# A change to a kernel

A Trainium2 kernel in raw Bass for eight cores. Each change is traced through the code before it is run; then its result is given, and at the end why.

## The inputs

From the reference program:

~~~python
D_MODEL = 1024
BATCH = 8
SEQ = 4096
DEPTH = 1
RET_HEADS = 8
RET_DK = 128
RET_DV = 256
RET_CHUNK = 128
ROPE_BASE = 10000.0
CONV_CH = D_MODEL
CONV_WIDTH = 31
D_FF = 2816
LN_EPS = 1e-5
QK_W = RET_HEADS * RET_DK
V_W = RET_HEADS * RET_DV
SPLIT_POINTS = tuple(int(p) for p in np.cumsum([QK_W, QK_W, V_W, V_W, CONV_CH, CONV_CH, D_MODEL]))
IN_W = 2 * QK_W + 2 * V_W + 2 * CONV_CH + 2 * D_MODEL
def setup_inputs(seed: int = 0) -> dict:
    key = jax.random.key(seed)
    ks = jax.random.split(key, 24)
    beta = (8.0 * DEPTH) ** -0.25
    L = DEPTH
    def nrm(k, shape, scale):
        return jax.random.normal(k, shape, jnp.float32) * scale
    def gain(k, shape):
        return 1.0 + 0.02 * jax.random.normal(k, shape, jnp.float32)
    return {
        "x": jax.random.normal(ks[0], (BATCH, SEQ, D_MODEL), jnp.float32),
        "ffn1_w_gate": nrm(ks[1], (L, D_MODEL, D_FF), D_MODEL ** -0.5),
        "ffn1_w_up": nrm(ks[2], (L, D_MODEL, D_FF), D_MODEL ** -0.5),
        "ffn1_w_down": nrm(ks[3], (L, D_FF, D_MODEL), beta * D_FF ** -0.5),
        "ln1_g": gain(ks[4], (L, D_MODEL)),
        "ln1_b": nrm(ks[5], (L, D_MODEL), 0.02),
        "w_in": nrm(ks[6], (L, D_MODEL, IN_W), D_MODEL ** -0.5),
        "b_in": nrm(ks[7], (L, IN_W), 0.02),
        "ret_gn_g": gain(ks[8], (L, V_W)),
        "conv_k": nrm(ks[9], (L, CONV_WIDTH, 1, CONV_CH), CONV_WIDTH ** -0.5),
        "conv_b": nrm(ks[10], (L, CONV_CH), 0.02),
        "conv_ln_g": gain(ks[11], (L, CONV_CH)),
        "conv_ln_b": nrm(ks[12], (L, CONV_CH), 0.02),
        "w_ret_o": nrm(ks[13], (L, V_W, D_MODEL), beta * V_W ** -0.5),
        "w_conv_o": nrm(ks[14], (L, CONV_CH, D_MODEL), beta * CONV_CH ** -0.5),
        "w_out": nrm(ks[15], (L, D_MODEL, D_MODEL), beta * D_MODEL ** -0.5),
        "ln2_g": gain(ks[16], (L, D_MODEL)),
        "ln2_b": nrm(ks[17], (L, D_MODEL), 0.02),
        "ffn2_w_gate": nrm(ks[18], (L, D_MODEL, D_FF), D_MODEL ** -0.5),
        "ffn2_w_up": nrm(ks[19], (L, D_MODEL, D_FF), D_MODEL ** -0.5),
        "ffn2_w_down": nrm(ks[20], (L, D_FF, D_MODEL), beta * D_FF ** -0.5),
        "ln3_g": gain(ks[21], (L, D_MODEL)),
        "ln3_b": nrm(ks[22], (L, D_MODEL), 0.02),
    }
~~~

## The kernel

This version passes the check below. Parts that the changes do not touch are left out, as marked.

~~~python
from contextlib import ExitStack
import numpy as np
import concourse.bass as bass
import concourse.mybir as mybir
from concourse.bass_utils import run_bass_kernel_spmd
F32 = mybir.dt.float32
BF16 = mybir.dt.bfloat16
AF = mybir.ActivationFunctionType
ALU = mybir.AluOpType
P = 128
D = 1024
SEQ = 4096
TT = 512
NT = SEQ // TT
DFF = 2816
NFC = DFF // P
H = 8
DV = 256
# ... lines 19 to 26 left out
NR = 3
NSH = 3
UPAD = 32
UW = UPAD + SEQ
SHW = TT + 28
# ... lines 32 to 39 left out
NCV = _c
# ... lines 41 to 54 left out
def _ffn_pieces(wg, wu, wd):
    ps = [np.concatenate([_blk(wg, i * P), _blk(wu, i * P)], 1) for i in range(NFC)]
    dn = np.concatenate([_blk(wd, oc * P) for oc in range(8)], 1)
    return ps + [dn[:, i * PC:(i + 1) * PC] for i in range(11)]
def _build_wall(inp):
# ... lines 60 to 64 left out
    wco, wro, wo = inp["w_conv_o"][0], inp["w_ret_o"][0], inp["w_out"][0]
    ps = _ffn_pieces(inp["ffn1_w_gate"][0], inp["ffn1_w_up"][0], inp["ffn1_w_down"][0])
# ... lines 67 to 81 left out
def _build_consts(inp):
    cv = np.zeros((P, NCV), np.float32)
# ... lines 84 to 125 left out
class Sem:
# ... lines 127 to 130 left out
        self.at = {}
# ... lines 132 to 134 left out
    def up(self, inst, key, by=1):
        self.n += by
        self.at[key] = self.n
        inst.then_inc(self.s, by)
    def __getitem__(self, key):
        return self.at.get(key, 1)
JOB = [("1", 6), ("1", 7)] + [("2", i) for i in range(NT - 2)]
def ln_of(f):
    return ("1" if f[0] == "1" else "3", f[1])
def ln_steps(ln):
    return ([("ls1", ln)] + [("lsub", ln, j) for j in range(4)] + [("ls2", ln)] + [("lmul", ln, j) for j in range(4)]
            + [("lno", ln, kc) for kc in range(8)])
def spread(main, side, first, count):
    out = []
    put = 0
    for i, m in enumerate(main):
        out.append(m)
        upto = len(side) * max(0, min(count, i - first + 1)) // count
# ... lines 153 to 158 stand in the diff
        out.append(("dn", f, oc))
        if oc > 0:
            out.append(("st", ln_of(f), oc - 1))
    return out
def head_steps(t, h):
    if h + 1 < H:
        return [("sc", t, h), ("q", t, h + 1), ("F",), ("ds", t, h), ("k", t, h + 1), ("F",), ("gg", t, h + 1, 0), ("o", t, h),
                ("gg", t, h + 1, 1), ("nm", t, h), ("v", t, h + 1), ("F",), ("rt", t, h), ("F",)]
    return [("sc", t, h), ("F",), ("ds", t, h), ("F",), ("o", t, h), ("nm", t, h), ("F",), ("rt", t, h), ("F",)]
def conv_steps(t, cc):
    out = [("cv", t, cc)]
    if cc + NSH < 8:
        out.append(("ush", t, cc + NSH))
    if cc > 0:
        out.append(("st", ("c", t), cc - 1))
    return out
def heads_with(t, f):
    units = [(16, [("gu", f, fc)]) for fc in range(NFC)]
    units += [(NFC, [("dn", f, oc)] + ([("st", ln_of(f), oc - 1)] if oc else [])) for oc in range(8)]
    out = []
# ... lines 179 to 187 stand in the diff
            if h < 2:
                out += conv_steps(t, conv)
                conv += 1
            due += 10 if h < 2 else 17 if h + 1 < H else 27
# ... lines 192 to 195 left out
        out += tags
    return out
def steps():
# ... lines 199 to 240 stand in the diff
              + [("w", PB[n] + h) for h in range(H) for n in ("qk", "gg", "v")]
              + [("w", PB["mg"] + i) for i in range(8)] + [("w", PB["co"] + i) for i in range(4)]
              + [("w", PB["ro"] + i) for i in range(8)] + [("w", PB["wo"] + i) for i in range(4)]
              + [("w", PB["F2"] + i) for i in range(NFP)])
NCS = 16
def casts_at(step):
    kind = step[0]
    if kind == "gu" and step[1][0] == "1" and step[1][1] < 6:
        t, fc = step[1][1], step[2]
        if t < 3:
            return 1 if t == 2 and fc >= 8 and fc % 4 == 0 else 0
        return 1 if t == 3 else 0
    if kind == "dn" and step[1][0] == "1" and step[1][1] < 6:
        return 1 if step[2] % 2 == 0 else 0
    if kind in ("sc", "ds", "o") and step[1] < 2:
# ... lines 256 to 262 stand in the diff
            + ["xb%d" % i for i in range(3)] + ["w%d" % i for i in range(NS1)] + ["f%d" % i for i in range(NS1)] + ["b%d" % i for i in range(NS1)]
            + ["c%d" % i for i in range(NCS)] + ["us%d" % i for i in range(NSH)] + ["sh%d" % i for i in range(NSH)]
            + ["cw"])}
# ... lines 266 to 271 left out
def slots_of(n):
    slot, count, before = [], [], []
    latest, times = {}, {}
    for g in range(n):
        s = g % NS1 if g < 2 * NFP else (g - 2 * NFP + 6) % NS2
        slot.append(s)
        times[s, g < NFP] = times.get((s, g < NFP), 0) + 1
        count.append(times[s, g < NFP])
        before.append(latest.get(s))
        latest[s] = g
    return slot, count, before
def _emit(sems, dmas, tables, dry):
# ... lines 284 to 295 left out
    udram = nc.dram_tensor("udram", [8, P, UW], BF16).ap()
    hb = nc.dram_tensor("hb", [NT, P, 8, TT], BF16).ap()
    hr = nc.dram_tensor("hr", [NT, P, 8, TT], F32).ap()
    hb2 = nc.dram_tensor("hb2", [NT, P, 8, TT], BF16).ap()
    hr2 = nc.dram_tensor("hr2", [NT, P, 8, TT], F32).ap()
    freed, bank_of, use_of = tables["freed"], tables["bank_of"], tables["use_of"]
    done_at, first_at, order = tables["done_at"], tables["first_at"], tables["order"]
    seq = steps()
# ... lines 304 to 306 left out
    with es:
        def sb(name, shape, dt):
            return es.enter_context(nc.sbuf_tensor(name, shape, dt))
        cv = sb("cv", [P, NCV], F32)
        ident = sb("ident", [P, P], BF16)
        ones = sb("ones", [P, P], BF16)
        bvb = sb("bvb", [1, 2048], BF16)
        mask = sb("mskb", [P, P], F32)
        mean = sb("mean", [P, TT], F32)
        var = sb("var", [P, TT], F32)
# ... lines 317 to 324 stand in the diff
        ve = sb("ve", [P, 4], F32)
# ... lines 326 to 333 stand in the diff
                v = v.bitcast(BF16)
            return v.rearrange("p (a b) -> p a b", b=b)
        ring = at(0, 12288, BF16, PC)
        sgate = at(8192, 4096)
        xb = [at(12288 + 2048 * j, 2048) for j in range(3)]
        xbf, xbf2 = xb[0], xb[1]
# ... lines 340 to 345 stand in the diff
        act3 = [at(28672 + 5632 * j, 5632) for j in range(3)]
        merged = at(28672, 2048)
        sh = at(34304, 3240, BF16, 4 * SHW)
        ust = at(37544, 768)
        qk = at(38312, 1024)
# ... lines 351 to 365 stand in the diff
        d_xb = [dmas["xb%d" % i] for i in range(3)]
        d_w = [dmas["w%d" % i] for i in range(NS1)]
        d_f = [dmas["f%d" % i] for i in range(NS1)]
        d_b = [dmas["b%d" % i] for i in range(NS1)]
        d_c = [dmas["c%d" % i] for i in range(NCS)]
        d_us = [dmas["us%d" % i] for i in range(NSH)]
        d_sh = [dmas["sh%d" % i] for i in range(NSH)]
        d_cw = dmas["cw"]
        def cvc(name, i=0):
            return cv[:, CV[name] + i:CV[name] + i + 1]
        def bank(name):
            return ps[:, bank_of.get(name, 0), :]
        def bank16(name):
            return ps[:, bank_of.get(name, 0), :].bitcast(BF16)
        def phase1(f):
            return f[0] == "1" and f[1] < 6
        def resid(f):
            kind, t = f
            if kind == "2":
                return res
            if kind == "c":
                return acc
            if kind == "3":
                return res if t == 7 else acc
            return (acc, res)[t % 2] if t < 6 else acc
        def ffn_resid(f):
            return resid(ln_of(f))
# ... lines 393 to 402 stand in the diff
                uses = [0]
                held = {}
                now = [0]
                def take(name):
                    u = uses[0]
                    uses[0] += 1
                    if dry:
                        order.append(name)
                        bank_of[name] = u % NB
                    if u >= NB:
                        by, value = freed.get(order[u - NB], (s_aev, 1))
                        e.wait_ge(by.s, value)
                    return u % NB
                def piece(inst, i):
                    if (inst, i) not in held:
                        g = len(held)
                        held[inst, i] = g
                        if dry:
                            first_at.setdefault(now[0], []).append(g)
# ... lines 422 to 440 left out
                def gu(f, fc):
                    inst, base, src, _ = ffn_of(f)
                    if fc == 0 and phase1(f):
                        e.wait_ge(d_xb[f[1] % 3].s, 16 * (f[1] // 3 + 1))
                    elif fc == 0 and f[0] == "1":
                        e.wait_ge(d_xc.s, d_xc[f])
                    elif fc == 0:
                        e.wait_ge(d_x2.s, d_x2[f])
                    g = piece(inst, base + fc)
                    dense(("g", f, fc), wv(g, 0, 8, P), src)
                    dense(("u", f, fc), wv(g, 1024, 8, P), src)
                    used(g, ("u", f, fc))
                def dn(f, oc):
                    inst, base, _, act = ffn_of(f)
                    if oc == 0:
                        e.wait_ge(s_un.s, s_un[f, NFC - 1])
                    name = ("d", f, oc)
                    b = take(name)
                    for fc in range(NFC):
                        i, r = divmod(oc * NFC + fc, 16)
                        g = piece(inst, base + NFC + i)
                        mm = e.matmul(ps[:, b, :], lhsT=ring[:, slot_of[g], r * P:(r + 1) * P], rhs=act[:, fc, :],
# ... lines 463 to 478 stand in the diff
                    g = piece(t, PB["glu"] + cc)
                    dense(("ga", t, cc), wv(g, 0, 8, P), xbf)
                    dense(("gb", t, cc), wv(g, 1024, 8, P), xbf)
                    used(g, ("gb", t, cc))
                def conv(t, cc):
                    n = 8 * t + cc
                    e.wait_ge(d_sh[n % NSH].s, 64 * (n // NSH + 1))
                    if cc == 0:
                        e.wait_ge(d_cw.s, 32 * (t + 1))
                    taps = cw[:, cc, :] if cc < 7 else cw7[:, 0, :]
                    b = take(("cv", t, cc))
                    v = sh[:, n % NSH, :].rearrange("p (g w) -> p g w", w=SHW)
                    for m in range(8):
                        for g in range(4):
                            o = (g * 8 + m) * 32
                            inst = e.matmul(ps[32 * g:32 * g + 32, b, :], lhsT=taps[:, o:o + 32], rhs=v[:, g, 4 * m:4 * m + TT],
                                            start=(m == 0), stop=(m == 7))
                    s_grp.up(inst, ("cv", t, cc))
# ... lines 497 to 520 left out
                def scores(t, h):
                    q, k = 2 * (h % 2), 2 * (h % 2) + 1
                    e.wait_ge(s_qadd.s, s_qadd[t, h])
                    e.wait_ge(s_kadd.s, s_kadd[t, h])
# ... lines 525 to 534 left out
                def dstate(t, h):
                    e.wait_ge(s_kzb.s, s_kzb[t, h])
                    e.wait_ge(s_aev.s, s_aev["v", t, h, 1])
# ... lines 538 to 558 left out
                def rtrans(t, h):
                    b = take(("rt", t, h))
                    for c in range(4):
                        e.wait_ge(s_aev.s, s_aev["o", t, h, c])
# ... lines 563 to 571 left out
                def co(t, oc):
                    g = piece(t, PB["co"] + oc // 2)
                    if oc == 0:
                        e.wait_ge(s_lno.s, s_lno[("c", t), 7])
# ... lines 576 to 583 left out
                def wo(t, oc):
                    if oc == 1:
                        return
                    if oc > 1:
                        g = piece(t, PB["wo"] + oc // 2)
                        dense(("wo", t, oc), wv(g, 1024 * (oc % 2), 8, P), merged)
                        used(g, ("wo", t, oc))
                        return
                    g = piece(t, PB["wo"])
                    b = [take(("wo", t, 0)), take(("wo", t, 1))]
                    e.wait_ge(s_mrg.s, s_mrg[t, 6])
                    for j in range(2):
                        w = wv(g, 1024 * j, 8, P)
                        for k in range(7):
                            e.matmul(ps[:, b[j], :], lhsT=w[:, k, :], rhs=merged[:, k, :], start=(k == 0), stop=False)
                    e.wait_ge(s_mrg.s, s_mrg[t, 7])
                    for j in range(2):
                        w = wv(g, 1024 * j, 8, P)
                        s_grp.up(e.matmul(ps[:, b[j], :], lhsT=w[:, 7, :], rhs=merged[:, 7, :], start=False, stop=True), ("wo", t, j))
                    used(g, ("wo", t, 1))
                e.wait_ge(s_init.s, s_init["ones"])
                for i, step in enumerate(seq):
                    now[0] = i
                    kind, a = step[0], step[1:]
                    if kind == "gu":
# ... lines 609 to 616 stand in the diff
                        conv(*a)
                    elif kind in ("q", "k"):
                        qk_proj(*a, "qk".index(kind))
                    elif kind == "gg":
# ... lines 621 to 623 left out
                    elif kind == "sc":
                        scores(*a)
                    elif kind == "ds":
# ... lines 627 to 631 left out
                    elif kind == "gt":
# ... lines 633 to 637 left out
                    elif kind == "wo":
                        wo(*a)
            @block.scalar
            def _(e):
                def evac(name, out, in_, func, **kw):
                    e.wait_ge(s_grp.s, s_grp[name])
# ... lines 644 to 653 stand in the diff
                    name = ("g", f, fc)
                    evac(name, sgt[:, n % NSG, :], bank(name), AF.Silu)
                def dn(f, oc):
                    e.wait_ge(s_dev.s, s_dev["d", f, oc])
                    square(ln_of(f), ffn_resid(f)[:, oc, :], oc)
                def ls1(ln):
                    e.wait_ge(s_stat.s, s_stat[ln, 7])
                    if ln_no[ln] > 0:
                        e.wait_ge(s_mul.s, s_mul[lns[ln_no[ln] - 1], 3])
                    s_msq.up(e.activation(out=msq[:], in_=ps[:, 6, :], func=AF.Square, scale=1.0 / D), ln)
                    s_mean.up(e.activation(out=mean[:], in_=ps[:, 6, :], func=AF.Copy, scale=1.0 / D), ln)
                def ls2(ln):
                    e.wait_ge(s_var.s, s_var[ln])
                    s_std.up(e.activation(out=var[:], in_=var[:], func=AF.Sqrt, bias=cvc("eps")), ln)
                def lno(ln, kc):
                    kind, t = ln
                    src = resid(ln)[:, kc, :]
                    if kind == "3":
                        return
                    e.wait_ge(s_mul.s, s_mul[ln, kc // 2])
                    if kind == "1" and t >= 6:
                        if kc == 0:
                            e.wait_ge(s_grp.s, s_grp["u", ln, NFC - 1])
                        s_lno.up(e.activation(out=xbf2[:, kc, :], in_=src, func=AF.Identity, bias=cvc("ln1_b", kc),
                                              scale=cvc("ln1_g", kc)), (ln, kc))
                        if kc == 7:
                            e.wait_ge(s_lno.s, s_lno[ln, 7])
# ... lines 681 to 684 left out
                    if kc == 0 and kind == "2":
                        e.wait_ge(s_grp.s, s_grp["co", t, 7])
# ... lines 687 to 692 left out
                    if kc == 7:
                        e.wait_ge(s_lno.s, s_lno[ln, 7])
                        d_hb.up(e.dma_start(out=(hb if kind == "1" else hb2)[t], in_=usbf[:]), ln, 16)
                def glu(t, cc):
                    if cc >= 2:
                        e.wait_ge(s_dev.s, s_dev["gb", t, cc - 2])
# ... lines 699 to 704 left out
                def conv(t, cc):
                    if cc == 0:
                        e.wait_ge(d_sa.s, d_sa[("1", 4) if t == 0 else ln_of(JOB[t - 1])])
                    name = ("cv", t, cc)
                    evac(name, acc[:, cc, :], bank(name), AF.Identity, bias=cvc("conv_b", cc), scale=0.5)
                    e.wait_ge(s_aev.s, s_aev[name])
                    square(("c", t), acc[:, cc, :], cc)
# ... lines 712 to 719 left out
                def scores(t, h):
                    if (t, h) == (0, 0):
                        e.wait_ge(s_init.s, s_init["z"])
                    else:
                        e.wait_ge(s_grp.s, s_grp[("o", t, h - 1, 1) if h else ("o", t - 1, 7, 1)])
# ... lines 725 to 728 left out
                    e.wait_ge(s_grp.s, s_grp[name])
# ... lines 730 to 734 left out
                def norm(t, h):
                    e.wait_ge(s_nmr.s, s_nmr[t, h])
                    if (t, h) != (0, 0):
                        e.wait_ge(s_grp.s, s_grp[("rt", t, h - 1) if h else ("rt", t - 1, 7)])
# ... lines 739 to 742 left out
                def gates(t, oc):
                    if oc >= 2:
                        e.wait_ge(s_mrg.s, s_mrg[t, oc - 2])
                    elif oc == 0:
                        e.wait_ge(s_qadd.s, s_qadd[t, 7])
                        e.wait_ge(s_kadd.s, s_kadd[t, 7])
# ... lines 749 to 752 left out
                def wo(t, oc):
                    e.wait_ge(s_dev.s, s_dev["wo", t, oc])
# ... lines 755 to 758 left out
                for step in seq:
# ... lines 760 to 771 left out
                    elif kind == "glu":
                        glu(*a)
                    elif kind == "cv":
                        conv(*a)
# ... lines 776 to 779 left out
                    elif kind == "sc":
                        scores(*a)
                    elif kind == "ds":
# ... lines 783 to 785 left out
                    elif kind == "gt":
                        gates(*a)
                    elif kind == "wo":
                        wo(*a)
                e.wait_ge(d_hb.s, d_hb.n)
                e.wait_ge(d_hx.s, d_hx.n)
            @block.vector
            def _(e):
# ... lines 794 to 804 stand in the diff
                    e.wait_ge(s_aev.s, s_aev["g", f, fc])
                    e.wait_ge(s_grp.s, s_grp[name])
                    s_un.up(e.scalar_tensor_tensor(out=act[:, fc, :], in0=sgt[:, n % NSG, :], scalar=0.5, in1=bank(name),
                                                   op0=ALU.mult, op1=ALU.mult), (f, fc))
# ... lines 809 to 815 stand in the diff
                    elif oc == 0:
                        by = d_la if R is acc else d_ls
                        e.wait_ge(by.s, by[f])
                    e.wait_ge(s_grp.s, s_grp[name])
                    if f[0] == "1":
                        done(e.scalar_tensor_tensor(out=R[:, oc, :], in0=R[:, oc, :], scalar=ALPHA, in1=bank(name),
# ... lines 822 to 829 stand in the diff
                    if ln_no[ln] > 0:
                        e.wait_ge(s_rstd.s, s_rstd[lns[ln_no[ln] - 1]])
                    s_var.up(e.scalar_tensor_tensor(out=var[:], in0=ps[:, 7, :], scalar=1.0 / D, in1=msq[:],
                                                    op0=ALU.mult, op1=ALU.subtract), ln)
                def lsub(ln, j):
                    v = resid(ln)[:, 2 * j:2 * j + 2, :]
# ... lines 836 to 841 stand in the diff
                    s_rstd.up(e.reciprocal(out=rstd[:], in_=var[:]), ln)
                def lmul(ln, j):
                    v = resid(ln)[:, 2 * j:2 * j + 2, :]
                    e.wait_ge(s_rstd.s, s_rstd[ln])
                    e.wait_ge(s_sub.s, s_sub[ln, j])
                    s_mul.up(e.tensor_tensor(out=v, in0=v, in1=rstd[:].unsqueeze(1).to_broadcast([P, 2, TT]), op=ALU.mult), (ln, j))
                def glu(t, cc):
                    n = 8 * t + cc
                    name = ("gb", t, cc)
                    e.wait_ge(s_aev.s, s_aev[name])
                    if n >= NSH:
# ... lines 853 to 861 stand in the diff
                    ta, tb = 2 * n, 2 * n + 1
                    if h == 0 and n == 0:
                        e.wait_ge(d_cst.s, 16 * (t + 1))
                        e.wait_ge(s_dev.s, s_dev["gb", t, 7])
                    e.wait_ge(s_grp.s, s_grp[name])
                    pv = bank(name)
                    if h > 0:
                        e.wait_ge((s_qadd, s_kadd)[n].s, (s_qadd, s_kadd)[n][t, h - 1])
                    e.scalar_tensor_tensor(out=tmp[:, ta, :], in0=pv, scalar=cvc(bn, h), in1=cst[:, 0, :], op0=ALU.add, op1=ALU.mult)
                    e.scalar_tensor_tensor(out=tmp[0:64, tb, :], in0=pv[64:128, :], scalar=cv[0:64, CV[bp] + h:CV[bp] + h + 1],
                                           in1=cst[0:64, 1, :], op0=ALU.add, op1=ALU.mult)
                    done(e.scalar_tensor_tensor(out=tmp[64:128, tb, :], in0=pv[0:64, :], scalar=cv[64:128, CV[bp] + h:CV[bp] + h + 1],
                                                in1=cst[64:128, 1, :], op0=ALU.add, op1=ALU.mult), name)
                def scores(t, h):
                    name = ("sc", t, h)
                    if (t, h) == (0, 0):
                        e.wait_ge(d_mask.s, 16)
                    e.wait_ge(s_grp.s, s_grp[name])
                    s_scb.up(e.tensor_tensor(out=scb[:], in0=bank(name).rearrange("p (c i) -> p c i", i=P),
                                             in1=mask[:].unsqueeze(1).to_broadcast([P, 4, P]), op=ALU.mult), (t, h))
                    freed[name] = (s_scb, s_scb.n)
                def dstate(t, h):
                    if (t, h) == (0, 0):
                        e.wait_ge(s_init.s, s_init["z"])
                    else:
                        e.wait_ge(s_sbf.s, s_sbf[(t, h - 1) if h else (t - 1, 7)])
                    for c in range(4):
                        name = ("ds", t, h, c // 2)
                        if c % 2 == 0:
                            e.wait_ge(s_grp.s, s_grp[name])
# ... lines 892 to 900 left out
                def outp(t, h):
                    for c in range(4):
                        name = ("o", t, h, c // 2)
                        if c % 2 == 0:
                            e.wait_ge(s_grp.s, s_grp[name])
# ... lines 906 to 911 left out
                def norm(t, h):
                    e.wait_ge(s_rs.s, s_rs[t, h])
                    s_nmr.up(e.scalar_tensor_tensor(out=nmr[:], in0=mv[:, :, 0], scalar=-1.0, in1=rs[:], op0=ALU.mult, op1=ALU.mult), (t, h))
                def rgate(t, h):
                    name = ("rt", t, h)
                    e.wait_ge(s_grp.s, s_grp[name])
                    for eb in range(2):
                        ec = 2 * h + eb
                        e.wait_ge(s_aev.s, s_aev["gg", t, h, eb])
                        s_gate.up(e.scalar_tensor_tensor(out=sgate[:, ec, :], in0=bank16(name)[:, eb * TT:(eb + 1) * TT],
                                                         scalar=cvc("gn_g", ec), in1=sgate[:, ec, :], op0=ALU.mult, op1=ALU.mult), (t, ec))
                    freed[name] = (s_gate, s_gate.n)
                def merge(kind, t, oc):
                    name = (kind, t, oc)
                    i = 2 * (oc % 2) + (1 if kind == "co" else 0)
                    e.wait_ge(s_aev.s, s_aev["gc" if kind == "co" else "gr", t, oc])
                    e.wait_ge(s_grp.s, s_grp[name])
                    done(e.scalar_tensor_tensor(out=tmp[:, i, :], in0=tmp[:, i, :], scalar=1.0, in1=bank(name),
                                                op0=ALU.add, op1=ALU.mult), name)
                def wo(t, oc):
                    name = ("wo", t, oc)
                    if oc == 0:
                        e.wait_ge(d_ls.s, d_ls["h", t])
# ... lines 935 to 942 stand in the diff
                for step in seq:
                    kind, a = step[0], step[1:]
                    if kind == "gu":
                        gu(*a, n)
# ... lines 947 to 953 left out
                    elif kind == "ls2":
                        ls2(*a)
                    elif kind == "lmul":
# ... lines 957 to 964 stand in the diff
                        scores(*a)
                    elif kind == "ds":
                        dstate(*a)
# ... lines 968 to 975 left out
                    elif kind == "wo":
                        wo(*a)
            @block.gpsimd
            def _(e):
# ... lines 980 to 987 left out
                def load_f1(g):
                    prior = before_of[g]
                    if prior is not None:
                        e.wait_ge(s_grp.s, s_grp[use_of[prior]])
                        e.wait_ge(d_b[slot_of[g]].s, 16 * count_of[prior])
                    d_f[slot_of[g]].up(e.dma_start(out=ring[:, slot_of[g], :], in_=wall[PB["F1"] + g]), g, 16)
                def rope(t, h, n):
                    name = ("qk"[n], t, h)
                    e.wait_ge(s_dev.s, s_dev[name])
                    inst = e.tensor_tensor(out=qk[:, 2 * (h % 2) + n, :], in0=tmp[:, 2 * n, :], in1=tmp[:, 2 * n + 1, :], op=ALU.add)
                    (s_qadd if n == 0 else s_kadd).up(inst, (t, h))
                def outp(t, h):
                    e.wait_ge(s_ve.s, s_ve[t, h])
                    if (t, h) != (0, 0):
                        e.wait_ge(s_aev.s, s_aev[("o", t, h - 1, 3) if h else ("o", t - 1, 7, 3)])
                    s_rs.up(e.tensor_tensor(out=rs[:], in0=ve[:], in1=half[:], op=ALU.pow), (t, h))
                def merge(t, oc):
                    i = 2 * (oc % 2)
# ... lines 1006 to 1011 stand in the diff
                        return
                    R = resid(ln)
                    if kind == "3":
                        e.wait_ge(s_mul.s, s_mul[ln, kc // 2])
                        g, b = "ln3_g", "ln3_b"
                    else:
                        e.wait_ge(s_lno.s, s_lno[ln, kc])
                        g, b = ("A_g1", "A_b1") if kind == "1" else ("A_g2", "A_b2")
                    s_lnf.up(e.tensor_scalar(out=R[:, kc, :], in0=R[:, kc, :], scalar1=cvc(g, kc), scalar2=cvc(b, kc),
                                             op0=ALU.mult, op1=ALU.add), (ln, kc))
                    if kc == 7 and ln != ("2", 7):
                        e.wait_ge(s_lnf.s, s_lnf[ln, 7])
                        to = {"1": hr, "2": hr2, "3": outT}[kind]
                        (d_sa if R is acc else d_ss).up(e.dma_start(out=to[t], in_=R[:]), ln, 16)
# ... lines 1026 to 1030 left out
                load_f1(2)
                s_init.up(e.memset(identf, 0.0), "i0")
                e.wait_ge(s_init.s, s_init["i0"])
                s_init.up(e.affine_select(out=identf, in_=identf, pattern=[[-1, P]], compare_op=ALU.not_equal,
# ... lines 1035 to 1041 stand in the diff
                e.wait_ge(d_cv.s, 16)
                e.tensor_scalar(out=cv[:, CV["A"]:CV["A"] + 32], in0=cv[:, CV["ln1_g"]:CV["ln1_g"] + 32],
                                scalar1=ALPHA, scalar2=None, op0=ALU.mult)
                s_cva.up(e.tensor_scalar(out=cv[:, CV["Y"]:CV["Y"] + 24], in0=cv[:, CV["bb"]:CV["bb"] + 24],
                                         scalar1=0.5, scalar2=None, op0=ALU.mult), "all")
                e.wait_ge(s_cva.s, s_cva["all"])
                for g in range(3, NS1):
# ... lines 1049 to 1055 stand in the diff
                    for g in sorted(done_at):
                        if done_at[g] == i and g + NS1 < NFP:
                            load_f1(g + NS1)
                    if kind == "gu":
                        f, fc = a
                        if fc == NFC - 1 and f[0] == "1" and f[1] < 3:
                            e.wait_ge(s_grp.s, s_grp["u", f, fc])
                            d_xb[f[1]].up(e.dma_start(out=xb[f[1]][:], in_=xT[f[1] + 3]), 1, 16)
                    elif kind in ("q", "k"):
                        rope(*a, "qk".index(kind))
                    elif kind == "o":
# ... lines 1067 to 1072 stand in the diff
                        e.wait_ge(s_grp.s, s_grp["u", ("1", 5), NFC - 1])
                        d_xc.up(e.dma_start(out=xbf2[:], in_=xT[6]), ("1", 6), 16)
                    if kind == "wo" and a == (0, 2):
                        e.wait_ge(d_hx.s, d_hx["1", 6])
# ... lines 1077 to 1082 stand in the diff
                            if kind == "gu":
                                e.wait_ge(s_grp.s, s_grp["g", a[0], a[1]])
                            elif kind == "dn":
                                e.wait_ge(s_grp.s, s_grp["d", a[0], a[1]])
# ... lines 1087 to 1092 left out
            def _(e):
                def load(g):
                    i = tables["nth"][g]
                    prior = before_of[g]
                    e.wait_ge(s_grp.s, s_grp[use_of[prior]])
                    if prior < NFP:
                        e.wait_ge(d_b[slot_of[prior]].s, 16 * count_of[prior])
# ... lines 1100 to 1109 left out
                def load_cw(t):
                    e.wait_ge(s_grp.s, s_grp["d", JOB[t - 1] if t else ("1", 5), 7])
# ... lines 1112 to 1117 left out
                def store_u(t, cc):
                    n = 8 * t + cc
                    e.wait_ge(s_dev.s, s_dev["gb", t, cc])
                    d_us[n % NSH].up(e.dma_start(out=udram[cc, :, UPAD + t * TT:UPAD + (t + 1) * TT], in_=ust[:, n % NSH, :]), n, 16)
                def load_sh(t, cc):
                    n = 8 * t + cc
                    if n >= NSH:
                        e.wait_ge(s_grp.s, s_grp["cv", (n - NSH) // 8, (n - NSH) % 8])
                    if n == 0:
                        e.wait_ge(d_uz.s, 128)
                    e.wait_ge(d_us[n % NSH].s, 16 * (n // NSH + 1))
                    for s in range(4):
                        src = udram[cc, :, t * TT + 1 + s:t * TT + 1 + s + SHW].rearrange("(g c) w -> c g w", c=32)
# ... lines 1131 to 1134 left out
                def load_job(t):
# ... lines 1136 to 1138 left out
                    prior = JOB[t - 1] if t <= NT else ("2", 6)
                    e.wait_ge(s_grp.s, s_grp["u", prior, NFC - 1])
# ... lines 1141 to 1144 left out
                for i, step in enumerate(seq):
# ... lines 1146 to 1149 left out
                    for g in range(nloads):
                        prior = before_of[g]
                        if g >= NFP and prior is not None and done_at.get(prior) == i:
                            load(g)
                    if kind == "gu":
                        f, fc = a
                        if f in (("1", 0), ("1", 1)) and fc == 14:
                            e.wait_ge(s_grp.s, s_grp["g", f, fc])
# ... lines 1158 to 1162 left out
                    elif kind == "dn":
# ... lines 1164 to 1172 left out
                        if f == ("1", 3) and oc == 0:
                            e.wait_ge(s_grp.s, s_grp["u", ("1", 5), NFC - 1])
# ... lines 1175 to 1185 left out
                    elif kind == "sc":
                        t, h = a
                        if h == 5:
                            f = JOB[t]
                            e.wait_ge(s_lno.s, s_lno[("c", t), 7])
# ... lines 1191 to 1200 left out
                        if h == 7 and t + 1 < NT:
                            e.wait_ge(s_dev.s, s_dev["k", t, 7])
                            d_cst.up(e.dma_start(out=cst[:], in_=csd[t + 1]), t + 1, 16)
                    elif kind == "gt":
# ... lines 1205 to 1207 left out
                        if oc == 7 and t + 1 < NT:
                            e.wait_ge(s_grp.s, s_grp["gc", t, 7])
# ... lines 1210 to 1221 left out
def _prep_inputs(inputs):
    inp = {k: np.asarray(v) for k, v in inputs.items()}
    wall = _build_wall(inp)
    cv, bv, cs, mask, cw = _build_consts(inp)
# ... lines 1226 to 1231 left out
def kernel(**inputs):
    in_maps = _prep_inputs(inputs)
    nc = build_program()
    res = run_bass_kernel_spmd(nc, in_maps, core_ids=list(range(len(in_maps))))
# ... lines 1236 to 1240 left out
~~~

## The check

Each version is built for the chip and then run in the instruction-level simulator with its race detector on. The run must end, and the outputs must be finite and agree with the reference within bounds. A version can fail by a data race, a semaphore race, a deadlock, NaN or inf, wrong values, a read of memory that it has not written, or a refusal by the build. The simulator fills memory that was never written with NaN and refuses most reads of bytes that still belong to an earlier tile.

## Change 1, to the kernel above

~~~diff
--- before.py
+++ after.py
@@ -153,6 +153,9 @@
         out += side[put:upto]
         put = upto
     return out + side[put:]
+def after(main, ln):
+    main = [main[0], ("st", ln, 7), main[1], ("ss", ln)] + main[2:]
+    return main, ln_steps(ln)
 def down_steps(f):
     out = []
     for oc in range(8):
@@ -179,9 +182,11 @@
     given, due = 0, 0.0
     conv = 0
     for h in range(H):
-        if h == 2:
-            out.append(("st", ("c", t), 7))
         for s in head_steps(t, h):
+            if h == 2 and s[0] == "sc":
+                out.append(("st", ("c", t), 7))
+            if h == 2 and s[0] == "ds":
+                out.append(("ss", ("c", t)))
             if s[0] != "F":
                 out.append(s)
                 continue
@@ -199,42 +204,43 @@
     seq = []
     for p in range(2):
         tiles = range(3 * p, 3 * p + 3)
-        main = [("gu", ("1", t), fc) for fc in range(NFC) for t in tiles]
+        main, side = [("gu", ("1", t), fc) for fc in range(NFC) for t in tiles], []
         if p:
-            main.insert(1, ("st", ("1", 2), 7))
-        seq += spread(main, ln_steps(("1", 2)) if p else [], 1, 9)
+            main, side = after(main, ("1", 2))
+        seq += spread(main, side, 3, 9)
         for t in tiles:
-            main = down_steps(("1", t))
+            main, side = down_steps(("1", t)), []
             if t > 3 * p:
-                main.insert(1, ("st", ("1", t - 1), 7))
-            seq += spread(main, ln_steps(("1", t - 1)) if t > 3 * p else [], 1, 8)
+                main, side = after(main, ("1", t - 1))
+            seq += spread(main, side, 3, 8)
     for t in range(NT):
         prior = ("1", 5) if t == 0 else ("2", t - 1)
-        main = [("glu", t, 0), ("st", prior, 7)]
-        for cc in range(1, 8):
+        main = []
+        for cc in range(8):
             main.append(("glu", t, cc))
-            if cc <= NSH:
+            if 1 <= cc <= NSH:
                 main.append(("ush", t, cc - 1))
         main += [("q", t, 0), ("k", t, 0), ("gg", t, 0, 0), ("gg", t, 0, 1), ("v", t, 0)]
-        seq += spread(main, ln_steps(prior), 1, 12)
+        main, side = after(main, prior)
+        seq += spread(main, side, 3, 12)
         main = heads_with(t, JOB[t])
-        seq += spread(main, ln_steps(("c", t)), main.index(("sc", t, 2)), 40)
-        main = [("gt", t, 0), ("st", ln_of(JOB[t]), 7)]
+        seq += spread(main, ln_steps(("c", t)), main.index(("ss", ("c", t))), 38)
+        main = [("gt", t, 0)]
         for oc in range(8):
             if oc + 1 < 8:
                 main.append(("gt", t, oc + 1))
             main += [("co", t, oc), ("ro", t, oc)]
-        seq += spread(main, ln_steps(ln_of(JOB[t])), 1, 14)
+        main, side = after(main, ln_of(JOB[t]))
+        seq += spread(main, side, 3, 14)
         for oc in range(8):
             seq.append(("wo", t, oc))
             if oc > 0:
                 seq.append(("st", ("2", t), oc - 1))
     for f, prior in ((("2", 6), ("2", 7)), (("2", 7), ("3", 6))):
-        main = [("gu", f, fc) for fc in range(NFC)]
-        main.insert(1, ("st", prior, 7))
-        seq += spread(main, ln_steps(prior), 1, 8)
+        main, side = after([("gu", f, fc) for fc in range(NFC)], prior)
+        seq += spread(main, side, 3, 8)
         seq += down_steps(f)
-    seq.append(("st", ("3", 7), 7))
+    seq += [("st", ("3", 7), 7), ("ss", ("3", 7))]
     seq += ln_steps(("3", 7))
     return seq
 CAST_ORDER = ([("w", PB["glu"] + i) for i in range(8)] + [("c", 0), ("c", 1)]
@@ -256,7 +262,7 @@
         return 1
     return 0
 def build_program():
-    names = ("grp aev dev stat ybf ysq mean msq var std rstd sub mul lno lnf qadd kadd scb kzb st sz sbf bn ve mvs rs nmr gate mrg "
+    names = ("grp aev dev stat yad ysq sqa mean msq var std rstd sub mul lno lnf qadd kadd scb kzb st sz sbf bn ve mvs rs nmr gate mrg "
              "init cva un").split()
     sems = {n: Sem("s_" + n) for n in names}
     dmas = {n: Sem("d_" + n) for n in (["cv", "mask", "bv", "uz", "hb", "hx", "la", "ls", "sa", "ss", "xt", "x2", "xc", "cst"]
@@ -317,8 +323,11 @@
         rstd = sb("rstd", [P, TT], F32)
         msq = rstd
         identf = rstd[:, 0:P]
-        ybf = sb("ybf", [P, NR, TT], BF16)
-        ysq = sb("ysq", [P, NR, TT], BF16)
+        ysq = sb("ysq", [P, 3, TT], BF16)
+        ysum = sb("ysum", [P, TT], F32)
+        qsum = sb("qsum", [P, TT], F32)
+        ysb = sb("ysb", [P, TT], BF16)
+        qsb = ysq[:, 0, :]
         sgt = sb("sgt", [P, NSG, TT], F32)
         st6 = sb("st6", [P, 4, 6], F32)
         mv = sb("mv", [P, 4, 2], F32)
@@ -326,8 +335,7 @@
         rs = sb("rs", [P, 4], F32)
         nmr = sb("nmr", [P, 4], F32)
         half = sb("half", [P, 4], F32)
-        zcol = sb("zcol", [P, UPAD], BF16)
-        U = sb("U", [P, 46760], F32)
+        U = sb("U", [P, 46248], F32)
         def at(o, n, dt=BF16, b=TT):
             v = U[:, o:o + n]
             if dt == BF16:
@@ -340,6 +348,7 @@
         cst = at(16384, 1024, F32)
         cw = at(30720, 3584, BF16, 1024)
         cw7 = at(17408, 512, BF16, 1024)
+        zcol = at(46200, 16, BF16, UPAD)[:, 0, :]
         res = at(18432, 4096, F32)
         acc = at(22528, 4096, F32)
         usbf = at(26624, 2048)
@@ -351,15 +360,15 @@
         vbf = at(39336, 1024, BF16, DV)
         rtok = at(40360, 512, BF16, DV)
         tmp = at(40872, 2048, F32)
-        scb = at(42920, 256, BF16, P)
-        kzb = at(43176, 256, BF16, P)
-        Sbf = at(43432, 512, BF16, DV)
-        T = at(43944, 768, F32, DV)
-        Zst = at(44712, 2048, F32, DV)
+        scb = at(17920, 256, BF16, P)
+        kzb = at(18176, 256, BF16, P)
+        Sbf = at(42920, 512, BF16, DV)
+        T = at(43432, 768, F32, DV)
+        Zst = at(44200, 2048, F32, DV)
         ps = es.enter_context(nc.psum_tensor("ps", [P, 8, TT], F32))
         for s in (*sems.values(), *dmas.values()):
             s.begin(nc, es)
-        (s_grp, s_aev, s_dev, s_stat, s_ybf, s_ysq, s_mean, s_msq, s_var, s_std, s_rstd, s_sub, s_mul, s_lno, s_lnf, s_qadd, s_kadd,
+        (s_grp, s_aev, s_dev, s_stat, s_yad, s_ysq, s_sqa, s_mean, s_msq, s_var, s_std, s_rstd, s_sub, s_mul, s_lno, s_lnf, s_qadd, s_kadd,
          s_scb, s_kzb, s_st, s_sz, s_sbf, s_bn, s_ve, s_mvs, s_rs, s_nmr, s_gate, s_mrg, s_init, s_cva, s_un) = sems.values()
         d_cv, d_mask, d_bv, d_uz, d_hb, d_hx, d_la, d_ls, d_sa, d_ss, d_xt, d_x2, d_xc, d_cst = (
             dmas[n] for n in ("cv", "mask", "bv", "uz", "hb", "hx", "la", "ls", "sa", "ss", "xt", "x2", "xc", "cst"))
@@ -393,10 +402,8 @@
         lns = [s[1] for s in seq if s[0] == "ls1"]
         ln_no = {ln: i for i, ln in enumerate(lns)}
         cast_no = {w: i for i, w in enumerate(CAST_ORDER)}
-        def ring_no(ln, kc):
-            return 8 * ln_no[ln] + kc
-        def chunk(n):
-            return lns[n // 8], n % 8
+        def prior_of(ln):
+            return lns[ln_no[ln] - 1] if ln_no[ln] else None
         with nc.Block() as block:
             @block.tensor
             def _(e):
@@ -463,16 +470,15 @@
                                       start=(fc == 0), stop=(fc == NFC - 1))
                         used(g, name)
                     s_grp.up(mm, name)
-                def st(ln, kc):
-                    n = ring_no(ln, kc)
-                    if kc == 0 and ln_no[ln] > 0:
-                        prior = lns[ln_no[ln] - 1]
+                def sums(ln):
+                    prior = prior_of(ln)
+                    if prior is not None:
                         e.wait_ge(s_mean.s, s_mean[prior])
                         e.wait_ge(s_var.s, s_var[prior])
-                    e.wait_ge(s_ybf.s, s_ybf[ln, kc])
-                    e.matmul(ps[:, 6, :], lhsT=ones[:], rhs=ybf[:, n % NR, :], start=(kc == 0), stop=(kc == 7))
-                    e.wait_ge(s_ysq.s, s_ysq[ln, kc])
-                    s_stat.up(e.matmul(ps[:, 7, :], lhsT=ones[:], rhs=ysq[:, n % NR, :], start=(kc == 0), stop=(kc == 7)), (ln, kc))
+                    e.wait_ge(s_yad.s, s_yad[ln, 7])
+                    e.matmul(ps[:, 6, :], lhsT=ones[:], rhs=ysb[:], start=True, stop=True)
+                    e.wait_ge(s_sqa.s, s_sqa[ln, 7])
+                    s_stat.up(e.matmul(ps[:, 7, :], lhsT=ones[:], rhs=qsb, start=True, stop=True), (ln, 7))
                 def glu(t, cc):
                     if cc == 0:
                         e.wait_ge(d_xt.s, d_xt[t])
@@ -609,8 +615,8 @@
                         gu(*a)
                     elif kind == "dn":
                         dn(*a)
-                    elif kind == "st":
-                        st(*a)
+                    elif kind == "ss":
+                        sums(*a)
                     elif kind == "glu":
                         glu(*a)
                     elif kind == "cv":
@@ -644,10 +650,11 @@
                     s_aev.up(e.activation(out=out, in_=in_, func=func, **kw), name)
                     freed[name] = (s_aev, s_aev.n)
                 def square(ln, src, kc):
-                    n = ring_no(ln, kc)
-                    if n >= NR:
-                        e.wait_ge(s_stat.s, s_stat[chunk(n - NR)])
-                    s_ysq.up(e.activation(out=ysq[:, n % NR, :], in_=src, func=AF.Square), (ln, kc))
+                    if kc >= 3:
+                        e.wait_ge(s_sqa.s, s_sqa[ln, max(kc - 3, 1)])
+                    elif kc == 0 and prior_of(ln) is not None:
+                        e.wait_ge(s_stat.s, s_stat[prior_of(ln), 7])
+                    s_ysq.up(e.activation(out=ysq[:, kc % 3, :], in_=src, func=AF.Square), (ln, kc))
                 def gu(f, fc, n):
                     if n >= NSG:
                         e.wait_ge(s_un.s, n - NSG + 1)
@@ -794,11 +801,17 @@
                 def done(inst, name):
                     s_dev.up(inst, name)
                     freed[name] = (s_dev, s_dev.n)
-                def ycast(ln, src, kc):
-                    n = ring_no(ln, kc)
-                    if n >= NR:
-                        e.wait_ge(s_stat.s, s_stat[chunk(n - NR)])
-                    s_ybf.up(e.tensor_copy(out=ybf[:, n % NR, :], in_=src), (ln, kc))
+                def sqadd(ln, kc):
+                    if kc == 0:
+                        return
+                    prior = prior_of(ln)
+                    e.wait_ge(s_ysq.s, s_ysq[ln, kc])
+                    if kc > 1:
+                        e.wait_ge(s_sqa.s, s_sqa[ln, kc - 1])
+                    elif prior is not None:
+                        e.wait_ge(s_sqa.s, s_sqa[prior, 7])
+                    s_sqa.up(e.tensor_tensor(out=qsb if kc == 7 else qsum[:], in0=ysq[:, 0, :] if kc == 1 else qsum[:],
+                                             in1=ysq[:, kc % 3, :], op=ALU.add), (ln, kc))
                 def gu(f, fc, n):
                     name = ("u", f, fc)
                     act = act3[f[1] % 3 if phase1(f) else 0]
@@ -809,7 +822,6 @@
                     freed[name] = (s_un, s_un.n)
                 def dn(f, oc):
                     name = ("d", f, oc)
-                    ln = ln_of(f)
                     R = ffn_resid(f)
                     if oc == 0 and f == ("2", 7):
                         e.wait_ge(s_lnf.s, s_lnf[("2", 7), 7])
@@ -822,8 +834,6 @@
                                                     op0=ALU.mult, op1=ALU.add), name)
                     else:
                         done(e.tensor_tensor(out=R[:, oc, :], in0=R[:, oc, :], in1=bank(name), op=ALU.add), name)
-                    e.wait_ge(s_dev.s, s_dev[name])
-                    ycast(ln, R[:, oc, :], oc)
                 def ls1(ln):
                     e.wait_ge(s_stat.s, s_stat[ln, 7])
                     e.wait_ge(s_msq.s, s_msq[ln])
@@ -836,6 +846,7 @@
                     if j == 0:
                         e.wait_ge(s_mean.s, s_mean[ln])
                         e.wait_ge(s_ysq.s, s_ysq[ln, 7])
+                        e.wait_ge(s_yad.s, s_yad[ln, 7])
                     s_sub.up(e.tensor_tensor(out=v, in0=v, in1=mean[:].unsqueeze(1).to_broadcast([P, 2, TT]), op=ALU.subtract), (ln, j))
                 def ls2(ln):
                     e.wait_ge(s_std.s, s_std[ln])
@@ -853,9 +864,6 @@
                         e.wait_ge(d_us[n % NSH].s, 16 * (n // NSH))
                     s_dev.up(e.scalar_tensor_tensor(out=ust[:, n % NSH, :], in0=tmp[:, 2 * (cc % 2) + 1, :], scalar=1.0,
                                                     in1=tmp[:, 2 * (cc % 2), :], op0=ALU.add, op1=ALU.mult), name)
-                def conv(t, cc):
-                    e.wait_ge(s_aev.s, s_aev["cv", t, cc])
-                    ycast(("c", t), acc[:, cc, :], cc)
                 def rope(t, h, n):
                     name = ("qk"[n], t, h)
                     bn, bp = (("bq", "bqp"), ("bk", "bkp"))[n]
@@ -935,8 +943,6 @@
                     e.wait_ge(s_grp.s, s_grp[name])
                     done(e.scalar_tensor_tensor(out=res[:, oc, :], in0=bank(name), scalar=0.5, in1=res[:, oc, :],
                                                 op0=ALU.mult, op1=ALU.add), name)
-                    e.wait_ge(s_dev.s, s_dev[name])
-                    ycast(("2", t), res[:, oc, :], oc)
                 e.wait_ge(d_cv.s, 16)
                 e.wait_ge(s_cva.s, s_cva["all"])
                 n = 0
@@ -957,8 +963,8 @@
                         lmul(*a)
                     elif kind == "glu":
                         glu(*a)
-                    elif kind == "cv":
-                        conv(*a)
+                    elif kind == "st":
+                        sqadd(*a)
                     elif kind in ("q", "k"):
                         rope(*a, "qk".index(kind))
                     elif kind == "sc":
@@ -1006,6 +1012,26 @@
                     e.wait_ge(s_dev.s, s_dev["ro", t, oc])
                     e.wait_ge(s_dev.s, s_dev["co", t, oc])
                     s_mrg.up(e.tensor_tensor(out=merged[:, oc, :], in0=tmp[:, i, :], in1=tmp[:, i + 1, :], op=ALU.add), (t, oc))
+                def yadd(ln, kc):
+                    if kc == 0:
+                        return
+                    kind, t = ln
+                    prior = prior_of(ln)
+                    R = resid(ln)
+                    if kind == "c":
+                        e.wait_ge(s_aev.s, s_aev["cv", t, kc])
+                    elif kind == "2":
+                        e.wait_ge(s_dev.s, s_dev["wo", t, kc])
+                    else:
+                        e.wait_ge(s_dev.s, s_dev["d", ("1" if kind == "1" else "2", t), kc])
+                    if kc > 1:
+                        e.wait_ge(s_yad.s, s_yad[ln, kc - 1])
+                    elif prior is not None:
+                        e.wait_ge(s_yad.s, s_yad[prior, 7])
+                    if kc == 7 and prior is not None:
+                        e.wait_ge(s_stat.s, s_stat[prior, 7])
+                    s_yad.up(e.tensor_tensor(out=ysb[:] if kc == 7 else ysum[:], in0=R[:, 0, :] if kc == 1 else ysum[:],
+                                             in1=R[:, kc, :], op=ALU.add), (ln, kc))
                 def lno(ln, kc):
                     kind, t = ln
                     if kind == "c":
@@ -1035,7 +1061,7 @@
                                           fill=1.0, base=0, channel_multiplier=1), "i1")
                 e.wait_ge(s_init.s, s_init["i1"])
                 e.tensor_copy(out=ident[:], in_=identf)
-                s_init.up(e.memset(zcol[:], 0.0), "zcol")
+                s_init.up(e.memset(zcol, 0.0), "zcol")
                 s_init.up(e.memset(half[:], -0.5), "half")
                 e.memset(cv[:, CV["eps"]:CV["eps"] + 1], EPS)
                 s_init.up(e.memset(ones[:], 1.0), "ones")
@@ -1049,7 +1075,7 @@
                     load_f1(g)
                 d_bv.up(e.dma_start(out=bvb[:], in_=bvrow), 0, 16)
                 for cc in range(8):
-                    d_uz.up(e.dma_start(out=udram[cc, :, 0:UPAD], in_=zcol[:]), cc, 16)
+                    d_uz.up(e.dma_start(out=udram[cc, :, 0:UPAD], in_=zcol), cc, 16)
                 k = 0
                 for i, step in enumerate(seq):
                     kind, a = step[0], step[1:]
@@ -1067,6 +1093,8 @@
                         outp(*a)
                     elif kind == "ro":
                         merge(*a)
+                    elif kind == "st":
+                        yadd(*a)
                     elif kind == "lno":
                         lno(*a)
                     if kind == "dn" and a == (("1", 3), 0):
@@ -1077,6 +1105,7 @@
                         d_xc.up(e.dma_start(out=xbf2[:], in_=xT[7]), ("1", 7), 16)
                     if kind == "glu" and a == (0, 0):
                         e.wait_ge(s_grp.s, s_grp["d", ("1", 5), 7])
+                        e.wait_ge(d_uz.s, 128)
                         s_init.up(e.memset(Zst[:], 0.0), "z")
                     for _ in range(casts_at(step)):
                         if k < len(CAST_ORDER):
~~~

### Trace

1. Hunks in order.
- `after` builds `[main[0], st7, main[1], ss] + rest`.
- `heads_with` puts `st(c,7)` before `sc` of h=2 and `ss(c)` before its `ds`. `steps` uses `after`, with `spread` starting at 3.
- Semaphores: `ybf` goes; `yad` and `sqa` come in.
- Buffers: `ybf` goes; `ysum`, `qsum`, `ysb` come in, and `qsb = ysq[:, 0, :]`.
- `U` shrinks. `zcol` moves into `U`; scb, kzb, Sbf, T and Zst move.
- PE `st` becomes `sums`: one matmul each into banks 6 and 7.
- Scalar `square` gets new guards. Vector loses `ycast` and gains `sqadd`; `lsub` also waits for `s_yad`.
- GpSimd gains `yadd`, and a `d_uz` wait before the Zst memset.

2. Space. Removed per partition: ybf 3·512·2 = 3072 bytes, zcol 64, U 512·4 = 2048. Added: ysum 2048, qsum 2048, ysb 1024. The net is −64 bytes, so it still fits.

3. New map of `U`, in floats.
- `xb[2]` is 16384..18432; cst 16384..17408; cw7 17408..17920; scb 17920..18176; kzb 18176..18432; res starts at 18432. Nothing later overlaps scb or kzb except xb[2].
- Sbf 42920..43432, T to 44200, Zst to 46248, which is exactly the end of `U`.
- zcol 46200..46216 lies inside Zst, but above act3[2], which ends at 45568.

4. Can scb or kzb be written while xb[2] is still live? Vector waits `s_grp[name]` for `sc(0,0)`, and scalar's `scores` also waits on `s_grp[name]`. PE matmuls complete in program order, and every `gu` on tile 5 is earlier. PE itself waited for the xb DMA. The regions are dead by then.

5. Can the Zst memset overwrite zcol while its DMAs read it? There are eight DMAs at 16 each, and `e.wait_ge(d_uz.s, 128)` demands the full total. The DMAs are issued earlier on the same queue and depend on nothing later. The memset also waits `s_grp["d", ("1", 5), 7]`, the last reader of act3[2], which covers 39936..45568. The first scalar and vector uses of the state wait `s_init["z"]`. Some Sbf writing lines are left out, but the printed head of `scores` has that wait. The zcol shape: 16 floats bitcast to 32 bf16, rearranged to [P,1,32], index 0, giving [P,32]; `memset(zcol)` and the DMA match it.

6. ysq slots. Squares kc 0..7 use slots 0,1,2,0,1,2,0,1.
- kc=3 refills slot 0, read by sqadd 1; the guard is `max(0,1)` = 1.
- kc=4 refills slot 1, also read by sqadd 1; guard 1.
- kc=5: slot 2, sqadd 2. kc=6: slot 0, sqadd 3. kc=7: slot 1, sqadd 4.

Each guard names the true last reader. sqadd 7 writes slot 0 as `qsb`; its last reader sqadd 6 is covered by `s_sqa[ln, kc - 1]`, and its last writer, square 6, by `s_ysq[ln, 7]`.

7. Next layer norm, first squares. kc=0 writes slot 0, where PE read `qsb`; scalar waits `s_stat[prior,7]`. That matmul itself followed `s_sqa[prior,7]`, so slots 1 and 2 are free for kc=1 and 2 without a wait of their own. The first layer norm has no prior and needs none.

8. Accumulators. qsum is written at kc=1 from slots 0 and 1 (a count covering square 1 covers square 0, on one FIFO engine). Each later add waits for the previous one, which the Trainium skill's VectorE page requires, since its DRAIN does not make a same-engine read-after-write safe. ysum on GpSimd likewise chains on `s_yad`. kc=1 waits for `s_yad[prior,7]`, and ysb's overwrite at kc=7 waits `s_stat[prior,7]`; the first matmul completes before the one that increments it.

9. Sources of yadd. c: `s_aev["cv",t,kc]`, written by scalar into acc. "2": `s_dev["wo",t,kc]`. "1" and "3": `s_dev["d",...]` with f kind "1" or "2". `resid` gives the same tensor as `ffn_resid`. All operands are SBUF, so the no-PSUM rule for GpSimd holds. The in-place `lsub` overwrites R only after `s_yad[ln,7]` and `s_ysq[ln,7]`. Removing ycast's waits exposes nothing: those two waits transitively cover `s_dev`, and for c the scalar write of acc.

10. Are the banks safe? `sums` waits `s_mean[prior]` (scalar issues msq before mean) and `s_var[prior]`. Readers wait `s_stat[ln,7]`. Both matmuls are start and stop alone, so no group shares the bank.

11. Deadlock through forward waits. In `down_steps(("1",1))` the list becomes dn0, st(("1",0),7), dn1, ss(("1",0)), st(("1",1),0), dn2... Scalar at dn0 performs square 0 and waits `s_stat[("1",0),7]`, produced three steps later. PE needs dn0 and dn1 (banks freed by vector's earlier adds, up to the sixth use back), then `s_yad` and `s_sqa`. Vector needs dn0, then sqadd 7, which needs square 7 of tile 0, already behind scalar. GpSimd needs `s_dev` of tile 0's dn7. None needs scalar past dn0, so the wait resolves. Vector's dn0 also waits for a residual load; for tile 2 that load follows tile 0's store, whose `lno` steps are spread in tile 1's block. The sync lines issuing the load are left out.

12. Other orders.
- Glu block: glu0, st7, glu1, ss, ush0; the first conv square finds the prior sums done.
- Heads: eight cv over two heads of four F marks; st(c,7) before `sc` 2, ss before `ds` 2. The job's 22 gu units cost 352 against 80 due by then, so its `dn` come long after.
- cv3's square waits sqadd 1, whose step follows cv2.
- gt block: gt0, st7, gt1, ss. The `wo` squares come afterwards.
- The tail places ss after st(("3",7),7).

No layer norm's st 1 precedes its predecessor's st 7, so the single ysum and qsum suffice.

13. `spread` with first=3: index 3 is ss, appended before any side step; for count 8 two steps (ls1, lsub 0) follow it. With 38 in the heads, 18·1//38 = 0. `ls1` never precedes its sums.

14. Names: the order yad, ysq, sqa, mean matches the unpacking. Keys `(ln,7)` on s_stat match both `ls1` waits. Each new semaphore is incremented by one engine only, so its waits are unambiguous. Uses of the dropped names in left-out lines cannot be seen.

15. Values: the y sum is fp32 over eight chunks and rounded to bf16 once; squares were already bf16. Summing 128 such partials with ones in fp32 gives errors comparable to before. The step-8 adds are elementwise, with same-quadrant SBUF inputs.

16. Weighing: no fault is found in the printed lines. The riskiest access is `qsb` sharing ysq slot 0, closed by `s_stat[prior_of(ln), 7]` at kc=0 and by `s_sqa[ln, kc - 1]`. The zcol overlap is next, closed by `d_uz` at 128. The expectation is a pass, with a small remaining risk of a hang or race through unseen sync lines.

Verdict before the run: it passes the check (chance of passing: 84 in 100).

### Result

The version passed the check. It also gave the right result on a Trainium2 chip.

## Why change 1 passed

A near version deadlocked:

~~~text
DeadlockException: Deadlock detected!
simulate(): machine quiescent with 5 timeline(s) still parked — deadlock:
  Core 0: ACT waits for DVE, DVE waits for ACT.
  Core 0: ACT is stuck at I-25066 (EventSemaphore, just before kernel.py:657): s_sqa (Sem106) is 7 and must be >= 8. DVE I-29629 (TensorTensor, kernel.py:813) would add 1, but comes 4 instructions after I-29625, where DVE is stuck; 216 more instructions would add to it.
  Core 0: DVE is stuck at I-29625 (EventSemaphore, just before kernel.py:853): s_std (Sem110) is 0 and must be >= 1. ACT I-25069 (Activation, kernel.py:674) would add 1, but comes 3 instructions after I-25066, where ACT is stuck; 31 more instructions would add to it.
[cut]
~~~

From that version to this one (the hunks that bear on the fault; 4 others are left out):

~~~diff
--- before.py
+++ after.py
@@ -324,5 +324,5 @@
         msq = rstd
         identf = rstd[:, 0:P]
-        ysq = sb("ysq", [P, 2, TT], BF16)
+        ysq = sb("ysq", [P, 3, TT], BF16)
         ysum = sb("ysum", [P, TT], F32)
         qsum = sb("qsum", [P, TT], F32)
@@ -361,9 +361,9 @@
         rtok = at(40360, 512, BF16, DV)
         tmp = at(40872, 2048, F32)
-        scb = at(42920, 256, BF16, P)
-        kzb = at(43176, 256, BF16, P)
-        Sbf = at(43432, 512, BF16, DV)
-        T = at(43944, 768, F32, DV)
-        Zst = at(44712, 2048, F32, DV)
+        scb = at(17920, 256, BF16, P)
+        kzb = at(18176, 256, BF16, P)
+        Sbf = at(42920, 512, BF16, DV)
+        T = at(43432, 768, F32, DV)
+        Zst = at(44200, 2048, F32, DV)
         ps = es.enter_context(nc.psum_tensor("ps", [P, 8, TT], F32))
         for s in (*sems.values(), *dmas.values()):
@@ -651,9 +651,9 @@
                     freed[name] = (s_aev, s_aev.n)
                 def square(ln, src, kc):
-                    if kc >= 2:
-                        e.wait_ge(s_sqa.s, s_sqa[ln, max(kc - 2, 1)])
+                    if kc >= 3:
+                        e.wait_ge(s_sqa.s, s_sqa[ln, max(kc - 3, 1)])
                     elif kc == 0 and prior_of(ln) is not None:
                         e.wait_ge(s_stat.s, s_stat[prior_of(ln), 7])
-                    s_ysq.up(e.activation(out=ysq[:, kc % 2, :], in_=src, func=AF.Square), (ln, kc))
+                    s_ysq.up(e.activation(out=ysq[:, kc % 3, :], in_=src, func=AF.Square), (ln, kc))
                 def gu(f, fc, n):
                     if n >= NSG:
~~~

The likeliest break was a scalar wait on a vector add issued behind an LN step that itself needs scalar. For `("1", 1)` the order is dn0, st7 of `("1", 0)`, dn1, ss, ls1, lsub0, st0, lsub1, lsub2, dn2, lsub3, ls2, st1, lmul0 to lmul2, dn3.

The near version has two slots, and its guard `max(kc - 2, 1)` makes square 2 wait for sqadd 1. Seven adds of the first LN give 7, so sqadd 1 of the second is count 8: the message's "is 7 and must be >= 8". Vector reaches it only after ls2, whose reciprocal waits for `s_std`; scalar's Sqrt follows dn2's square. The ids match: wait, square, wait, Sqrt on ACT (I-25066 to I-25069); wait, reciprocal, two waits, add on DVE (I-29625 to I-29629). Each queue is in order, so neither moves.

Here `ysq[:, kc % 3, :]` gives square 2 a slot of its own and `if kc >= 3` drops its wait. Square 3 waits for sqadd 1, whose step st1 precedes dn3; later guards also name earlier steps. The code and message decide this. The chip result is reported for this version; no chip run of the near one is shown.

The trace in hindsight. The forecast was right. Step 6 came closest: it names each slot's last reader and the guards from kc=3, and step 12 puts sqadd 1's step ahead of cv3. The trace never ran dn2 against ls2 in the down block; step 11 tested only square 0's wait on `s_stat`, so the ordering that the third slot protects is closed for conv alone.

Step 12's 80 is the sum due at `sc` of head 2; the F mark before that head's `ds` adds 17, so 97 is due at `ss`, still far below 352.

Step 11's "up to the sixth use back" rests on an unprinted `NB`, and its load by sync on left-out lines; step 14 says so of dropped names. The pass settles, for the simulator, step 16's doubt about a hang or race through unseen sync lines; the chip run gave right values.

To carry over. When a ring's reuse guard makes one in-order engine wait for another, place the awaited instruction in the second engine's order: if it is issued later than a step that waits for the first engine's later work, the ring is too shallow. Check the clamped first guards, such as `max(kc - 2, 1)`, by hand.
